# A change to a kernel

A Trainium2 kernel in raw Bass. Each change is traced through the code before it is run; then its result is given, and at the end why.

## The inputs

From the reference program:

~~~python
D_MODEL = 1024
BATCH = 1
SEQ = 128
DEPTH = 2
DEC_BATCH = 1
DEC_SEQ = 256
PAST_LEN = 128
GRID_W = 64
Q_BLOCK = 128
RET_CHUNK = 128
ROPE_BASE = 10000.0
EPS = 1e-6
MLA_HEADS = 8
MLA_NOPE = 64
MLA_ROPE = 32
MLA_V = 64
MLA_Q_LORA = 384
MLA_KV_LORA = 256
GQA_HEADS = 8
GQA_KV_HEADS = 2
GQA_HD = 64
RET_HEADS = 4
RET_DK = 64
RET_DV = 128
DIFF_HEADS = 4
DIFF_D = 64
DIFF_DV = 128
N_BRANCH = 4
BRANCH_W = 512
N_EXPERTS = 32
TOP_K = 4
N_GROUPS = 4
TOPK_GROUPS = 2
EXPERT_FF = 256
SHARED_FF = 256
ROUTE_SCALE = 2.5
IN_COLS = (MLA_Q_LORA + MLA_KV_LORA + MLA_ROPE
           + (GQA_HEADS + 2 * GQA_KV_HEADS) * GQA_HD
           + RET_HEADS * (2 * RET_DK + 2 * RET_DV)
           + DIFF_HEADS * (4 * DIFF_D + DIFF_DV)
           + N_BRANCH * D_MODEL)
kernel_name = "hybrid_diffusion_prefix_trunk_step"
~~~

The reference program's inputs, by name, type and shape:

~~~text
x_prompt: float32 [1, 128, 1024]
x_sample: float32 [1, 256, 1024]
cache_mla_ckv: float32 [1, 2, 128, 256]
cache_mla_kpe: float32 [1, 2, 128, 32]
cache_gqa_k: float32 [1, 2, 128, 2, 64]
cache_gqa_v: float32 [1, 2, 128, 2, 64]
cache_diff_k: float32 [1, 2, 128, 4, 2, 64]
cache_diff_v: float32 [1, 2, 128, 4, 128]
state_ret: float32 [1, 2, 2, 4, 64, 128]
c: float32 [1, 1024]
c_ctx: float32 [1024]
w_mod: float32 [2, 1024, 6144]
b_mod: float32 [2, 6144]
g_pre1: float32 [2, 1024]
g_post1: float32 [2, 1024]
g_pre2: float32 [2, 1024]
g_post2: float32 [2, 1024]
w_in: float32 [2, 1024, 8608]
g_mla_q: float32 [2, 384]
w_mla_uq: float32 [2, 384, 768]
g_mla_kv: float32 [2, 256]
w_mla_ukv: float32 [2, 256, 1024]
g_gqa_q: float32 [2, 64]
g_gqa_k: float32 [2, 64]
ret_decay: float32 [2, 2, 4]
g_ret: float32 [2, 512]
diff_lambda: float32 [2, 4, 64]
g_diff: float32 [2, 128]
w_br: float32 [2, 4, 512, 1024]
w_out: float32 [2, 1024, 1024]
w_router: float32 [2, 1024, 32]
b_router: float32 [2, 32]
w_exp_gu: float32 [2, 32, 1024, 512]
w_exp_down: float32 [2, 32, 256, 1024]
w_sh_gu: float32 [2, 1024, 512]
w_sh_down: float32 [2, 256, 1024]
~~~

## The kernel

This version passes the check below. Parts that the changes do not touch are left out, as marked.

~~~python
import math
from contextlib import ExitStack
import numpy as np
import concourse.bass as bass
from concourse import mybir
P = 128
D = 1024
KD = D // P
T = 3
DEPTH = 2
F32 = mybir.dt.float32
U32 = mybir.dt.uint32
# ... lines 13 to 17 left out
C = 512
Q_LORA, KV_LORA, M_ROPE, M_NOPE, M_V, M_HEADS = 384, 256, 32, 64, 64, 8
M_HD = M_NOPE + M_ROPE
HALF = M_HEADS // 2
HD, G_HEADS, G_KV = 64, 8, 2
R_HEADS, R_DK, R_DV = 4, 64, 128
F_HEADS, F_DV = 4, 128
NE, TOPK, NG, TOPG, FF = 32, 4, 4, 2, 256
# ... lines 26 to 29 left out
SEG = {}
# ... lines 31 to 36 left out
ZC = _at
SEGS = list(SEG)
Z_CQ, Z_CKV, Z_KPE = 0, Q_LORA, Q_LORA + KV_LORA
Z_GQ, Z_GK = SEG["gq"][0], SEG["gkv"][0]
# ... lines 41 to 54 left out
K_ID, K_DF, K_DB, K_MF, K_MB, K_C64 = 0, 128, 256, 384, 512, 640
# ... lines 56 to 89 left out
        self.number, self.taker, self.rank, self.banks, self.before = {}, {}, {}, {}, {}
        self.taken = {"act": 0, "dve": 0}
        self.last = {}
    def add(self, key, taker, bank=None):
        assert key not in self.number
        self.number[key] = len(self.number)
        self.taker[key] = taker
        self.taken[taker] += 1
        self.rank[key] = self.taken[taker]
        self.banks[key] = self.number[key] % 8 if bank is None else bank
        self.before[key] = self.last.get(self.banks[key])
        self.last[self.banks[key]] = key
    def filled(self, key):
        return self.number[key] + 1
    def bank(self, key):
        return self.banks[key]
# ... lines 106 to 111 left out
def plan_jobs():
    jobs = PsumJobs()
# ... lines 114 to 187 left out
            jobs.add(("out", c, t), "act")
    for k in range(KD):
        jobs.add(("h2", k), "act")
    for t in range(T):
# ... lines 192 to 203 stand in the diff
    for i in range(2):
        for h in range(2):
            jobs.add(("xt", i, h), ("act", "dve")[h], BANK_XT + h)
    jobs.add(("gu", 0), "dve", BANK_GU)
# ... lines 208 to 211 left out
NT = NE + MORE + 1
BANK_XT, BANK_GU, BANK_AT, BANK_Y = 0, 2, 4, 5
STEP = (("xt0", "act"), ("xt1", "dve"), ("gu", "dve"), ("aT", "act"), ("y0", "act"), ("y1", "dve"))
TURN_JOBS, TURN_TAKEN = 2 * len(STEP), 6
JOBS = plan_jobs()
SLOTS = 3
SLOT = KD * C
RAW, HIGHS = 4, 2
PIECE = 4 * C
SPLITS = [("z", s, h) for s in SEGS for h in range(2)]
# ... lines 222 to 225 left out
SPLITS, PIECES = SPLITS + _gates + _out, PIECES + _gates + _out
OUT_PIECES = len(SPLITS) - len(_out)
PIECE_AT = {key: i for i, key in enumerate(PIECES)}
# ... lines 229 to 237 left out
def trunk(nc, a):
    J = JOBS
    with ExitStack() as ctx:
        def sb(name, n, parts=P):
            return ctx.enter_context(nc.sbuf_tensor(name, [parts, n], F32))
        def sb_twice(name, n):
            at = -(-nc.sbuf_base // 32) * 32
# ... lines 245 to 248 left out
        zf = sb("zf", 13824)
# ... lines 250 to 269 left out
        vm = sb("vm", 4 * M_HEADS * M_V)
# ... lines 271 to 284 left out
        psum = ctx.enter_context(nc.psum_tensor("psum", [P, 8, C], F32))
# ... lines 286 to 298 left out
        S = dict(zip(names + landed_names, sems))
# ... lines 300 to 305 left out
        def cview(at, n):
            return const[:, at:at + n]
        ident = cview(K_ID, P)
        xv = x[:, :].rearrange("p (t n) -> p t n", t=T)
        hTv = hT[:, :].rearrange("p (k n) -> p k n", k=KD)
# ... lines 311 to 319 left out
        qTv = qT[:, :].rearrange("p (s b n) -> p s b n", s=2, b=4)
        kTv = kT[:, :].rearrange("p (s b n) -> p s b n", s=2, b=4)
# ... lines 322 to 327 left out
        kfb = km[:, :].rearrange("p (t h f d) -> p t h f d", t=T, h=R_HEADS, f=2)
# ... lines 329 to 344 left out
        gtmp = kTv[:, 1, 3]
# ... lines 346 to 348 left out
        m_row = z[:, :, Z_M:Z_M + D]
        acc = zf[:, 0:3 * D].rearrange("p (t n) -> p t n", t=T)
        xn2 = zf[:, 3 * D:6 * D].rearrange("p (t n) -> p t n", t=T)
# ... lines 352 to 357 stand in the diff
        xg = zf[:, 7680:9728].rearrange("p (s n) -> p s n", s=2)
        xT = zf[:, 9728:11776].rearrange("p (s k n) -> p s k n", s=2, k=KD)
        yrow = zf[:, 11776:13824].rearrange("p (s n) -> p s n", s=2)
        ybuf = zf[:, 7680:13824].rearrange("p (s n) -> p s n", s=6)
        slot_f, weight, slot_u = vm[:, 1024:1036], vm[:, 1036:1048], vm[:, 1048:1060].bitcast(U32)
        token_f, token_u = vm[:, 1060:1063], vm[:, 1063:1066].bitcast(U32)
        tokens = vm[:, 1068:1068 + NT].bitcast(U32)
        index = vm[:, 1120:1122].bitcast(U32)
        expert_f, expert_u = vm[:, 1124:1124 + NT], vm[:, 1172:1172 + NT].bitcast(U32)
        turns_f, turns_u = vm[:, 1220:1221], vm[:, 1221:1222].bitcast(U32)
        ones = vm[:, 1232:1360]
        iota = const[:, K_IOTA:K_IOTA + NE]
        earlier = vm[:, 0:RANK_COLS]
        before = earlier.rearrange("p (i j) -> p i j", i=NE)
        rt = Pb[:, :].rearrange("p (s t e) -> p s t e", s=12, t=T)
        R_EXP, R_SC, R_SEL, R_RANK, R_COMB, R_MSEL, R_TOP, R_GRP, R_POS, R_SLOT, R_TMP, R_ROW = range(12)
        def mod_weights(m):
            at = m % SLOTS * SLOT
            return W[:, at:at + SLOT].rearrange("p (k n) -> p k n", k=KD)
        def piece_size(key):
            return {"uq": (3, HALF * M_HD), "ukv": (2, C)}.get(key[0], (4, SEG[key[1]][1] if key[0] == "z" else C))
        def piece(key, tensor=W):
            k, n = piece_size(key)
            at = PIECE_AT[key] % RAW * PIECE
            return tensor[:, at:at + k * n].rearrange("p (k n) -> p k n", k=k)
        def high(j, tensor=Wr):
            k, n = piece_size(SPLITS[j])
            at = (RAW + j % HIGHS) * PIECE
# ... lines 386 to 390 left out
        def expert_gu(s):
            return W[:, s * SLOT:(s + 1) * SLOT].rearrange("p (k n) -> p k n", k=KD)
        def expert_dn(s):
            return W[:, 2 * SLOT + s * SLOT // 2:2 * SLOT + (s + 1) * SLOT // 2].rearrange("p (k n) -> p k n", k=2)
# ... lines 395 to 398 left out
        def filled(key):
            return S["psum_filled"], J.filled(key)
        def emptied(key):
            return S["act_emptied" if J.taker[key] == "act" else "dve_emptied"], J.rank[key]
        def bank(key, n=C, parts=slice(0, P)):
            return psum[parts, J.bank(key), 0:n]
# ... lines 405 to 412 left out
        def in_turn(turn, e, name):
            order = [(i, n) for i in range(2) for n, _ in STEP]
            at = order.index((e, name))
# ... lines 416 to 432 left out
            def link(ins):
                n[0] += 1
                ins.then_inc(sem, 1)
                eng.wait_ge(sem, n[0])
# ... lines 437 to 452 left out
        def keys_of(t):
            return (0,) if t == 0 else (1, 2, 3)
        def queries(g, h, t):
            if g in ("ma", "mb"):
                return qTv[0:M_HD, 0 if g == "ma" else 1, h, t * P:(t + 1) * P]
            return qTv[64 * (h % 2):64 * (h % 2) + 64, 0, h // 2, t * P:(t + 1) * P]
        def keys(g, h, t):
            cols = slice(0, P) if t == 0 else slice(P, 4 * P)
            if g in ("ma", "mb"):
                return kTv[0:M_HD, 0 if g == "ma" else 1, h, cols]
            return kTv[64 * (h % 2):64 * (h % 2) + 64, 0, h // (G_HEADS // G_KV), cols]
# ... lines 464 to 476 left out
        with nc.Block() as block:
# ... lines 478 to 486 left out
            def _(act):
                act.wait_ge(silc_in, 32)
                nc.scalar.activation(silT[:, :], silT[:, :], ACT.Silu).then_inc(silc_ready, 1)
                act.wait_ge(silc_ready, 1)
                act.wait_ge(zeros_ready, 1)
                act.dma_start(a["y_slots"].rearrange("(p i) n -> p i n", i=NT)[:, NE:, :],
                              vm[:, None, 0:D].to_broadcast([P, NT - NE, D])).then_inc(zeros_out, 16)
            @block.vector
            def _(dve):
                nc.vector.memset(vm[:, 0:D], 0.0).then_inc(zeros_ready, 1)
        with nc.Fori(0, DEPTH) as l:
            with nc.Block() as block:
                @block.sync
                def _(sp):
                    for m in range(12):
                        if m >= SLOTS:
                            sp.wait_ge(*filled(("mod", m - SLOTS)))
                        sp.dma_start(mod_weights(m), rows(a["w_mod"], l)[:, m * C:(m + 1) * C].rearrange("(k p) n -> p k n", p=P)
                                     ).then_inc(landed(("mod", m))[0], 16)
                    def source(key):
# ... lines 507 to 510 left out
                        half = slice(key[-1] * 4 * P, (key[-1] + 1) * 4 * P)
                        if kind == "z":
                            at, n = SEG[key[1]]
                            return rows(a["w_in"], l)[half, at:at + n]
                        if kind == "gl":
                            at = ZC + key[1] * D + c * C
# ... lines 517 to 520 left out
                    for i, key in enumerate(PIECES):
                        sp.wait_ge(*(piece_used(PIECES[i - RAW]) if i >= RAW else filled(("mod", 9 + i // 2))))
                        sp.dma_start(piece(key), source(key).rearrange("(k p) n -> p k n", p=P)).then_inc(landed(key)[0], 16)
                    def load_gate_up(s, src):
                        sp.dma_start(expert_gu(s), src.rearrange("(k p) n -> p k n", p=P)).then_inc(S[f"gu_landed{s}"], 16)
# ... lines 526 to 543 left out
                    def write_rows(turn, e, less=(0, 0)):
# ... lines 545 to 548 left out
                        dst = a["y_slots"].rearrange("(p i) n -> p i n", i=NT)[:, bass.ds(turn * 2 + e, 1), :].rearrange("p o n -> p (o n)")
# ... lines 550 to 568 left out
                def _(pool):
# ... lines 570 to 596 left out
                    for kt in range(4):
                        src = tile_rows(c_gk, Z_GK, G_KV * HD, kt).rearrange("p (k d) -> p k d", d=HD)
# ... lines 599 to 675 left out
                def _(act):
# ... lines 677 to 690 left out
                    for buf, name in ((c_ckv, "cache_mla_ckv"), (c_kpe, "cache_mla_kpe"), (c_gk, "cache_gqa_k"),
                                      (c_gv, "cache_gqa_v"), (c_dk, "cache_diff_k"), (c_dv, "cache_diff_v")):
                        src = a[name][0][bass.ds(l, 1)]
                        src = src.rearrange({3: "o s n -> (o s) n", 4: "o s k d -> (o s) (k d)",
                                             5: "o s h c d -> (o s) (h c d)"}[len(a[name].shape) - 1])
                        dma(buf[:, :], src)
                    for r in range(2):
                        src = a["state_ret"][0][bass.ds(l, 1)].rearrange("o r h k v -> (o r) k h v")[r]
# ... lines 699 to 741 left out
                    def empty_z(s, t):
                        at, n = SEG[s]
# ... lines 744 to 746 left out
                    for j in range(Z_PIECES):
                        _, s, half = SPLITS[j]
# ... lines 749 to 757 left out
                    def softmax_maps(g):
                        m = MAPS[g]
                        for i in range(len(m) + 3):
                            if i < len(m):
# ... lines 762 to 768 left out
                                nc.scalar.activation(Pb[:, (i % 3) * 384:(i % 3) * 384 + n], bank(("S",) + key, n), ACT.Exp,
                                                     bias=nmax[:, i % 4:i % 4 + 1], scale=1.0,
                                                     accum_out=rsum[:, i % 4:i % 4 + 1]).then_inc(S["act_emptied"], 1)
                            if 2 <= i < len(m) + 2 and J.taker[("PT",) + m[i - 2]] == "act":
                                empty_turned(i - 2, m)
                    def empty_turned(i, m):
# ... lines 775 to 779 left out
                        nc.scalar.activation(PTb[:, (i % 2) * 384:(i % 2) * 384 + n], bank(key, n),
                                             ACT.Copy).then_inc(S["act_emptied"], 1)
                    for c, g in enumerate(("ma", "mb")):
                        for t in range(T):
# ... lines 784 to 786 left out
                            nc.scalar.activation(qmv[:, t], bank(("qm", c, t), 384).rearrange("p (h d) -> p h d", h=HALF),
                                                 ACT.Copy).then_inc(S["act_emptied"], 1)
                        for h in range(HALF):
# ... lines 790 to 792 left out
                            nc.scalar.activation(qTv[0:M_HD, c, h, :], bank(("mqT", c, h), 384, slice(0, M_HD)), ACT.Copy,
                                                 scale=M_HD ** -0.5).then_inc(S["act_emptied"], 1)
                        softmax_maps(g)
                    for b in range(4):
                        act.wait_ge(*filled(("gqT", b)))
                        nc.scalar.activation(qTv[:, 0, b, :], bank(("gqT", b), 384), ACT.Copy,
                                             scale=HD ** -0.5).then_inc(S["act_emptied"], 1)
# ... lines 800 to 805 left out
                    for b in range(4):
                        act.wait_ge(*filled(("dqT", b)))
                        nc.scalar.activation(qTv[:, 1, b, :], bank(("dqT", b), 384), ACT.Copy,
                                             scale=HD ** -0.5).then_inc(S["act_emptied"], 1)
                    m = MAPS["d"]
                    for i in range(len(m) + 2):
                        if i < len(m):
                            n = P * len(keys_of(m[i][2]))
                            for w in range(2):
# ... lines 815 to 821 left out
                                nc.scalar.activation(Pb[:, s * 384:s * 384 + n], bank((("S1", "S2")[w],) + m[i], n), ACT.Exp,
                                                     bias=nmax[:, r:r + 1], scale=1.0,
                                                     accum_out=rsum[:, r:r + 1]).then_inc(S["act_emptied"], 1)
                        if 1 <= i < len(m) + 1:
                            empty_turned(i - 1, m)
                        if i >= 2:
# ... lines 828 to 831 left out
                            if i >= 4:
                                act.wait_ge(S["act_emptied"], J.rank[("O",) + m[i - 4]])
                            nc.scalar.activation(c_ckv[:, (i % 2) * F_DV:(i % 2 + 1) * F_DV], bank(("O",) + key, F_DV), ACT.Square,
                                                 accum_out=stat[:, 12 + t * 4 + h:13 + t * 4 + h]).then_inc(S["act_emptied"], 1)
                    for j in range(Z_PIECES, Z_PIECES + HIGHS):
                        split_high(j)
                    for b in range(2):
                        act.wait_ge(*filled(("rqT", b)))
                        nc.scalar.activation(qTv[:, 0, b, :], bank(("rqT", b), 384), ACT.Copy).then_inc(S["act_emptied"], 1)
                    for b in range(2):
                        act.wait_ge(*filled(("rkT", b)))
                        nc.scalar.activation(qTv[:, 0, 2 + b, :], bank(("rkT", b), 384), ACT.Copy).then_inc(S["act_emptied"], 1)
                    for h in range(R_HEADS):
                        act.wait_ge(*filled(("qfbT", h)))
                        nc.scalar.activation(qfbT[:, h, :], bank(("qfbT", h), 384), ACT.Copy).then_inc(S["act_emptied"], 1)
                    for t in range(T):
                        act.wait_ge(*filled(("R", t)))
# ... lines 849 to 852 left out
                        ins.then_inc(S["act_emptied"], 1)
# ... lines 854 to 861 left out
                    def gate(n, c, t):
# ... lines 863 to 866 left out
                        nc.scalar.activation(gs[i % 4], bank(("gl", n, c, t)), ACT.Sigmoid).then_inc(S["act_emptied"], 1)
                    for j in range(Z_PIECES, OUT_PIECES):
                        kind, n, c, half = SPLITS[j]
                        if (kind, c, half) == ("gl", 0, 0):
                            for k in range(4):
                                act.wait_ge(*filled(("oT", n, k)))
                                nc.scalar.activation(oT_split[0][:, k], bank(("oT", n, k), 384), ACT.Copy).then_inc(S["oT_high"], 1)
# ... lines 874 to 879 left out
                    for k in range(KD):
                        act.wait_ge(*filled(("mgT", k)))
                        nc.scalar.activation(merged_split[0][:, k], bank(("mgT", k), 384), ACT.Copy).then_inc(S["mgT_high"], 1)
                    def empty_out(c, t):
                        act.wait_ge(*filled(("out", c, t)))
                        nc.scalar.activation(m_row[:, t, c * C:(c + 1) * C], bank(("out", c, t)), ACT.Copy).then_inc(S["act_emptied"], 1)
                    for j in range(OUT_PIECES, len(SPLITS)):
                        _, c, half = SPLITS[j]
# ... lines 888 to 901 left out
                    for t in range(T):
                        act.wait_ge(*filled(("hrow", t, 1)))
                        nc.scalar.activation(xn2[:, t, C:], bank(("hrow", t, 1)), ACT.Copy).then_inc(S["act_emptied"], 1)
                    act.wait_ge(*filled(("route",)))
                    nc.scalar.activation(rt[:, R_EXP], bank(("route",), T * NE).rearrange("p (t e) -> p t e", t=T), ACT.Exp,
                                         scale=-1.0).then_inc(S["act_emptied"], 1)
                    act.dma_start(a["slot_tokens"].rearrange("(p i) o -> p (i o)", i=NT), a["no_tokens"]).then_inc(S["table_reset"], 16)
                    for t in range(T):
# ... lines 910 to 923 stand in the diff
                    act.wait_ge(*filled(("gu", 0)))
                    nc.scalar.activation(silu[:, 0, :], psum[:, BANK_GU, 0:FF], ACT.Silu).then_inc(S["silu_ready"], 1)
                    turns = turns_of(act)
                    def steps(turn, last=False):
                        for e in range(2):
                            less = LESS["filled"][e] if last else 0
                            if not last:
                                act.wait_ge(*job_filled(turn, e, "xt0"))
                                nc.scalar.activation(xT[:, e, 0:4].rearrange("p k n -> p (k n)"), psum[:, BANK_XT, :],
                                                     ACT.Copy).then_inc(S["act_emptied"], 1)
                            if not (last and e == 1):
                                act.wait_ge(*job_filled(turn, e, "gu", 2 if last else 0))
                                nc.scalar.activation(silu[:, 1 - e, :], psum[:, BANK_GU + 1 - e, 0:FF], ACT.Silu).then_inc(S["silu_ready"], 1)
                            act.wait_ge(*job_filled(turn, e, "aT", less))
                            nc.scalar.activation(aT[:, e].rearrange("p f n -> p (f n)"), psum[:, BANK_AT, 0:FF],
                                                 ACT.Copy).then_inc(S["act_emptied"], 1)
                            act.wait_ge(*job_filled(turn, e, "y0", less))
                            act.wait_ge(S[f"y_written{e}"], turn * 16 + 16)
                            nc.scalar.activation(yrow[:, e, 0:C], psum[:, BANK_Y, :], ACT.Copy).then_inc(S["act_emptied"], 1)
# ... lines 943 to 949 left out
                def _(dve):
# ... lines 951 to 959 left out
                    def empty(key, dst, src):
                        dve.wait_ge(*filled(key))
                        V.tensor_copy(dst, src).then_inc(S["dve_emptied"], 1)
# ... lines 963 to 989 left out
                    for m in range(12):
                        dve.wait_ge(*filled(("mod", m)))
                        cols = modrow[:, m * C:(m + 1) * C]
                        V.tensor_tensor(cols, cols, bank(("mod", m), C, slice(0, 2)), ALU.add).then_inc(S["dve_emptied"], 1)
# ... lines 994 to 1033 left out
                    def norm_low_rank(c):
                        at, n, g, done = ((Z_CQ, Q_LORA, "q", "cq_ready"), (Z_CKV, KV_LORA, "kv", "ckv_ready"))[c]
# ... lines 1036 to 1063 left out
                    for kt in range(4):
                        src = c_kpe[:, :] if kt == 1 else z[:, (0, None, 1, 2)[kt], Z_KPE:Z_KPE + M_ROPE]
# ... lines 1066 to 1098 left out
                            V.tensor_copy(vmv[:, kt, c * HALF:(c + 1) * HALF, :], both[:, :, M_NOPE:]).then_inc(S["dve_emptied"], 1)
# ... lines 1100 to 1114 left out
                    for dst, at, q in ((qfb, Z_RQ, 0), (kfb, Z_RK, 2)):
                        src = z[:, :, at:at + R_HEADS * R_DK].rearrange("p t (h d) -> p t h d", h=R_HEADS)
# ... lines 1117 to 1149 left out
                    dve.wait_ge(*filled(("KV", 1)))
                    V.tensor_tensor(state2[0:64], state1[0:64], psum[0:64, J.bank(("KV", 1)), :].rearrange("p (h v) -> p h v", h=R_HEADS),
                                    ALU.add).then_inc(S["dve_emptied"], 1)
                    dve.wait_ge(*filled(("KV", 2)))
                    V.tensor_tensor(state1[64:128], state1[64:128], psum[64:128, J.bank(("KV", 2)), :].rearrange("p (h v) -> p h v", h=R_HEADS),
                                    ALU.add).then_inc(S["dve_emptied"], 1)
                    dve.wait_ge(*emptied(("KV", 2)))
                    V.tensor_copy(state1[0:64], state0v[0:64]).then_inc(S["state_ready"], 1)
                    for t in range(T):
                        for odd in range(2):
                            key = ("A", t, odd)
                            dve.wait_ge(*filled(key))
                            V.tensor_tensor(AT[t][:, odd::2], bank(key, 2 * P).rearrange("p (h n) -> p h n", h=2), mask[:, odd::2],
                                            ALU.mult).then_inc(S["dve_emptied"], 1)
                    split_activations(h_split_gates, 2)
                    dve.wait_ge(*emptied(("R", T - 1)))
# ... lines 1166 to 1170 left out
                    def merge(n, c, t):
                        i = GATES.index((n, c, t))
                        dst = merged[:, t, c * C:(c + 1) * C]
                        dve.wait_ge(*emptied(("gl", n, c, t)))
                        dve.wait_ge(*filled(("br", n, c, t)))
                        V.tensor_tensor(dst if n == 0 else gtmp, bank(("br", n, c, t)), gs[i % 4],
                                        ALU.mult).then_inc(S["dve_emptied"], 1)
# ... lines 1178 to 1180 left out
                    for j in range(Z_PIECES, OUT_PIECES):
                        kind, n, c, half = SPLITS[j]
                        if (kind, c, half) == ("gl", 0, 0):
                            for k in range(4):
                                dve.wait_ge(S["oT_high"], 4 * n + k + 1)
                                V.tensor_tensor(oT_split[1][:, k], bank(("oT", n, k), 384), oT_split[0][:, k].bitcast(F32),
                                                ALU.subtract).then_inc(S["dve_emptied"], 1)
# ... lines 1188 to 1194 left out
                    for k in range(KD):
                        dve.wait_ge(S["mgT_high"], k + 1)
                        V.tensor_tensor(merged_split[1][:, k], bank(("mgT", k), 384), merged_split[0][:, k].bitcast(F32),
                                        ALU.subtract).then_inc(S["dve_emptied"], 1)
# ... lines 1199 to 1220 left out
                    dve.wait_ge(*emptied(("route",)))
# ... lines 1222 to 1257 left out
                    chosen = rt[:, R_TOP]
                    V.tensor_scalar(chosen, rt[:, R_RANK], float(TOPK), None, ALU.is_lt).then_inc(S["chosen_ready"], 1)
                    dve.wait_ge(S["chosen_ready"], 1)
                    link(V.tensor_tensor(rt[:, R_COMB], rt[:, R_SC], chosen, ALU.mult))
                    link(V.tensor_reduce(mu[:, 0:3], rt[:, R_COMB], AX, ALU.add))
                    link(V.reciprocal(mu[:, 0:3], mu[:, 0:3]))
                    link(V.scalar_tensor_tensor(rt[:, R_COMB], rt[:, R_COMB], ROUTE_SCALE,
                                                mu[:, 0:3, None].to_broadcast([P, T, NE]), ALU.mult, ALU.mult))
# ... lines 1266 to 1278 stand in the diff
                    dve.wait_ge(*filled(("place",)))
                    link(V.tensor_scalar(pos, counts[:, 0:T], -1.0, None, ALU.add))
                    link(V.tensor_scalar(row_base, counts[:, T], float(2 * P), None, ALU.is_gt))
                    V.scalar_tensor_tensor(row_more, counts[:, T], float(P), row_base, ALU.is_gt, ALU.add).then_inc(S["dve_emptied"], 1)
                    dve.wait_ge(*emptied(("place",)))
                    link(V.tensor_tensor_scan(row_end, row_more, row_more, 0.0, ALU.add, ALU.max))
                    link(V.tensor_tensor(row_base, row_end, row_more, ALU.subtract))
                    q1, q2 = rt[:, R_GRP], rt[:, R_EXP]
                    link(V.tensor_scalar(q1, pos, float(P), None, ALU.is_ge))
                    link(V.tensor_scalar(q2, pos, float(2 * P), None, ALU.is_ge))
                    link(V.scalar_tensor_tensor(slot, pos, float(NT), iota[:, None, :].to_broadcast([P, T, NE]), ALU.mult, ALU.add))
                    link(V.scalar_tensor_tensor(rt[:, R_SEL, 0], row_base, float(NE - P * NT), iota, ALU.add, ALU.subtract))
                    link(V.tensor_tensor(tmp, q1, rt[:, R_SEL, 0:1].to_broadcast([P, T, NE]), ALU.mult))
# ... lines 1292 to 1298 left out
                    for src, dst in ((slot, slot_f), (rt[:, R_COMB], weight)):
                        link(V.tensor_tensor(val, hot, src[:, :, None, :].to_broadcast([P, T, TOPK, NE]), ALU.mult))
                        link(V.tensor_reduce(dst.rearrange("p (t k) -> p t k", t=T), val, AX, ALU.add))
                    for t in range(T):
                        ins = V.tensor_scalar(token_f[:, t:t + 1], const[:, K_POS + 3:K_POS + 4], float(t * P), None, ALU.add)
# ... lines 1304 to 1309 stand in the diff
                    j = iota[:, 0:MORE + 1, None].to_broadcast(shape)
                    link(V.tensor_tensor(within, row_base[:, None, :].to_broadcast(shape), j, ALU.is_le))
                    link(V.tensor_tensor(below, row_end[:, None, :].to_broadcast(shape), j, ALU.is_gt))
                    link(V.tensor_tensor(within, within, below, ALU.mult))
                    link(V.tensor_tensor(within, within, iota[:, None, :].to_broadcast(shape), ALU.mult))
                    link(V.tensor_copy(expert_f[:, 0:NE], iota))
                    link(V.tensor_reduce(expert_f[:, NE:NT], within, AX, ALU.add))
                    link(V.tensor_scalar(tmp[:, 0, 0:6], iota[:, 0:12:2], row_end[:, NE - 1:NE], None, ALU.is_lt))
                    link(V.tensor_reduce(turns_f, tmp[:, 0, 0:6], AX, ALU.add))
# ... lines 1319 to 1326 stand in the diff
                    product(BANK_GU, 0, T + 1)
                    turns = turns_of(dve)
                    def steps(turn, last=False):
                        for e in range(2):
                            less = LESS["filled"][e] if last else 0
                            if not last:
                                dve.wait_ge(*job_filled(turn, e, "xt1"))
                                V.tensor_copy(xT[:, e, 4:8].rearrange("p k n -> p (k n)"), psum[:, BANK_XT + 1, :]).then_inc(S["dve_emptied"], 1)
# ... lines 1335 to 1338 left out
                            V.tensor_copy(yrow[:, e, C:], psum[:, BANK_Y + 1, :]).then_inc(S["dve_emptied"], 1)
# ... lines 1340 to 1342 left out
                    for i in range(T * TOPK):
                        dve.wait_ge(S[f"y_landed{i % 6}"], 16 * (i // 6 + 1))
                        V.scalar_tensor_tensor(acc[:, i // TOPK], ybuf[:, i % 6], weight[:, i:i + 1], acc[:, i // TOPK], ALU.mult,
                                               ALU.add).then_inc(S["summed"], 1)
                        dve.wait_ge(S["summed"], i + 1)
                    residual(acc, 1, 5)
                @block.tensor
                def _(pe):
# ... lines 1351 to 1357 stand in the diff
                    def turn_rows(key, sources, n=P):
                        bank_free(key)
                        for i, src in enumerate(sources):
                            ins = nc.tensor.transpose(psum[0:n, J.bank(key), i * P:(i + 1) * P], src, ident)
# ... lines 1362 to 1374 stand in the diff
                        for k in range(KD):
                            col = (q * KD + k) * 2
                            ins = nc.tensor.transpose(psum[:, J.bank(("modT",)), col:col + 2], modrow[:, at + k * P:at + (k + 1) * P],
                                                      const[0:2, K_ID:K_ID + 2])
                    ins.then_inc(S["psum_filled"], 1)
# ... lines 1380 to 1382 left out
                    pe.wait_ge(*emptied(("h1", KD - 1)))
                    def project_split(j, src, k0):
# ... lines 1385 to 1389 left out
                        for t in range(T):
# ... lines 1391 to 1397 left out
                            if last:
                                ins.then_inc(S["psum_filled"], 1)
# ... lines 1400 to 1411 left out
                    def softmax_maps(g):
                        m = MAPS[g]
                        for i in range(len(m) + 3):
# ... lines 1415 to 1421 stand in the diff
                                base = (j % 3) * 384
                                turn_rows(("PT",) + m[j], [Pb[:, base + b * P:base + (b + 1) * P] for b in range(len(keys_of(m[j][2])))])
                            if i >= 3:
                                weigh_values(m[i - 3], (i - 3) % 2)
                    def weigh_values(mp, s):
                        key = ("O",) + mp
# ... lines 1428 to 1434 stand in the diff
                        if c == 0:
                            pe.wait_ge(*emptied(("cqT", 2)))
                        pe.wait_ge(*landed(("uq", c)))
# ... lines 1438 to 1471 left out
                    for i in range(len(m) + 2):
                        if i < len(m):
                            _, h, t = m[i]
                            cols = slice(0, P) if t == 0 else slice(P, 4 * P)
                            for s in range(2):
# ... lines 1477 to 1483 stand in the diff
                            pe.wait_ge(S["pd_ready"], j + 1)
                            base = (j % 2) * 384
                            turn_rows(("PT",) + m[j], [Pb[:, base + b * P:base + (b + 1) * P] for b in range(len(keys_of(m[j][2])))])
# ... lines 1487 to 1495 left out
                    def retained(t, h):
                        return z[:, t, Z_RV + h * R_DV:Z_RV + (h + 1) * R_DV]
                    def part(key, h):
                        return psum[:, J.bank(key), h * P:(h + 1) * P]
# ... lines 1500 to 1506 stand in the diff
                        for odd in range(2):
                            key = ("A", t, odd)
# ... lines 1509 to 1515 stand in the diff
                    for t in range(T):
                        bank_free(("R", t))
                        pe.wait_ge(*emptied(("A", t, 1)))
                        for h in range(R_HEADS):
# ... lines 1520 to 1526 stand in the diff
                            pe.wait_ge(S["head_normed"], n - 1)
                        for k in range(4):
                            turn_rows(("oT", n, k), [z[:, t, OUT_COLS[n] + k * P:OUT_COLS[n] + (k + 1) * P] for t in range(T)])
                        pe.wait_ge(S["h_split"], 2)
                        for c in range(2):
                            for half in range(2):
# ... lines 1533 to 1538 left out
                    pe.wait_ge(*emptied(("mgT", KD - 1)))
# ... lines 1540 to 1542 left out
                    for k in range(KD):
                        turn_rows(("h2", k), [xn2[:, t, k * P:(k + 1) * P] for t in range(T)])
                    pe.wait_ge(*emptied(("h2", KD - 1)))
                    for t in range(T):
                        for c in range(2):
# ... lines 1548 to 1598 stand in the diff
                        for h in range(2):
                            bank_free(("xt", i, h))
                        turn_gathered(i)
                    pe.wait_ge(*emptied(("xt", 0, 0)))
# ... lines 1603 to 1606 left out
                    pe.wait_ge(S["act_emptied"], J.taken["act"])
                    pe.wait_ge(S["dve_emptied"], J.taken["dve"])
                    turns = turns_of(pe)
                    def steps(turn, last=False):
                        for e in range(2):
# ... lines 1612 to 1619 left out
                            if not (last and e == 1):
                                if last:
                                    pe.wait_ge(*job_emptied(*before, "xt0"))
                                    pe.wait_ge(*job_emptied(*before, "xt1"))
                                pe.wait_ge(S[f"gu_landed{1 - e}"], turn * 16 + 32)
# ... lines 1625 to 1637 stand in the diff
            nc.gpsimd.dma_reset(range(sems[0].num, sems[-1].num + 1))
            nc.gpsimd.sem_clear(range(sems[0].num, sems[-1].num + 1))
            nc.all_engine_barrier()
        with nc.Block() as block:
# ... lines 1642 to 1654 left out
def kernel(**inputs):
# ... lines 1656 to 1661 left out
    arrays.update(consts=consts, earlier=earlier, lam_init=lam_init, no_tokens=no_tokens)
# ... lines 1663 to 1665 left out
    a["y_slots"] = nc.dram_tensor("y_slots", (P * NT, D), F32, kind="Internal").ap()
# ... lines 1667 to 1671 left out
~~~

## The check

Each version is built for the chip and then run in the instruction-level simulator with its race detector on. The run must end, and the outputs must be finite and agree with the reference within bounds. A version can fail by a data race, a semaphore race, a deadlock, NaN or inf, wrong values, a read of memory that it has not written, or a refusal by the build. The simulator fills memory that was never written with NaN and refuses most reads of bytes that still belong to an earlier tile.

## Change 1, to the kernel above

~~~diff
--- before.py
+++ after.py
@@ -192,12 +192,10 @@
         for c in range(2):
             jobs.add(("hrow", t, c), "act" if c else "dve")
     jobs.add(("route",), "act")
-    jobs.add(("gu", "s", 0), "dve")
     for t in range(T):
-        if t == T - 1:
-            jobs.add(("place",), "dve")
-        if t + 1 < T:
-            jobs.add(("gu", "s", t + 1), "dve")
+        jobs.add(("gu", "s", t), "dve")
+    jobs.add(("place",), "dve")
+    for t in range(T):
         jobs.add(("aT", "s", t), "act")
         jobs.add(("y", "s", t, 0), "dve")
         jobs.add(("y", "s", t, 1), "dve")
@@ -352,6 +350,8 @@
         av = zf[:, 6144:6656].rearrange("p (s n) -> p s n", s=2)
         silu = zf[:, 6656:7168].rearrange("p (s n) -> p s n", s=2)
         aT = zf[:, 7168:7680].rearrange("p (s f n) -> p s f n", s=2, f=2)
+        shared = zf[:, 6144:6912].rearrange("p (t n) -> p t n", t=T)
+        shared_T = zf[:, 6912:7680].rearrange("p (t f n) -> p t f n", t=T, f=2)
         cmp1 = zf[:, 7680:10752].rearrange("p (t i j) -> p t i j", t=T, i=NE)
         cmp2 = zf[:, 10752:13824].rearrange("p (t i j) -> p t i j", t=T, i=NE)
         cmpj = zf[:, 7680:10752].rearrange("p (t n) -> p t n", t=T)
@@ -910,14 +910,13 @@
                         act.wait_ge(*emptied(("hrow", t, 0)))
                         act.wait_ge(*emptied(("hrow", t, 1)))
                         act.dma_start(a["token_rows"][t * P:(t + 1) * P, :], xn2[:, t, :]).then_inc(S["rows_out"], 16)
-                    for t in range(T + 1):
-                        if t < T:
-                            act.wait_ge(*filled(("gu", "s", t)))
-                            nc.scalar.activation(silu[:, t % 2, :], bank(("gu", "s", t), FF), ACT.Silu).then_inc(S["silu_ready"], 1)
-                        if t:
-                            act.wait_ge(*filled(("aT", "s", t - 1)))
-                            nc.scalar.activation(aT[:, (t - 1) % 2].rearrange("p f n -> p (f n)"), bank(("aT", "s", t - 1), FF),
-                                                 ACT.Copy).then_inc(S["act_emptied"], 1)
+                    for t in range(T):
+                        act.wait_ge(*filled(("gu", "s", t)))
+                        nc.scalar.activation(shared[:, t], bank(("gu", "s", t), FF), ACT.Silu).then_inc(S["silu_ready"], 1)
+                    for t in range(T):
+                        act.wait_ge(*filled(("aT", "s", t)))
+                        nc.scalar.activation(shared_T[:, t].rearrange("p f n -> p (f n)"), bank(("aT", "s", t), FF),
+                                             ACT.Copy).then_inc(S["act_emptied"], 1)
                     for i in range(2):
                         act.wait_ge(*filled(("xt", i, 0)))
                         nc.scalar.activation(xT[:, i, 0:4].rearrange("p k n -> p (k n)"), psum[:, BANK_XT, :], ACT.Copy).then_inc(S["act_emptied"], 1)
@@ -1266,13 +1265,6 @@
                     def product(gu, s, n):
                         dve.wait_ge(S["silu_ready"], n)
                         V.tensor_tensor(av[:, s], psum[:, gu, FF:2 * FF], silu[:, s], ALU.mult).then_inc(S["dve_emptied"], 1)
-                    product(J.bank(("gu", "s", 0)), 0, 1)
-                    product(J.bank(("gu", "s", 1)), 1, 2)
-                    for c in range(2):
-                        empty(("y", "s", 0, c), acc[:, 0, c * C:(c + 1) * C], bank(("y", "s", 0, c)))
-                    product(J.bank(("gu", "s", 2)), 0, 3)
-                    for c in range(2):
-                        empty(("y", "s", 1, c), acc[:, 1, c * C:(c + 1) * C], bank(("y", "s", 1, c)))
                     counts = bank(("place",), (T + 1) * NE).rearrange("p (t e) -> p t e", t=T + 1)
                     row_more, row_base, row_end = (rt[:, R_ROW, i] for i in range(3))
                     pos, slot, tmp = rt[:, R_POS], rt[:, R_SLOT], rt[:, R_TMP]
@@ -1304,6 +1296,9 @@
                     link(ins)
                     V.tensor_copy(token_u, token_f)
                     V.tensor_copy(slot_u, slot_f).then_inc(S["slots_ready"], 1)
+                    for t in range(T):
+                        dve.wait_ge(S["silu_ready"], t + 1)
+                        V.tensor_tensor(shared[:, t], bank(("gu", "s", t))[:, FF:2 * FF], shared[:, t], ALU.mult).then_inc(S["dve_emptied"], 1)
                     within = zf[:, 12800:12800 + NE * (MORE + 1)].rearrange("p (j e) -> p j e", e=NE)
                     below = zf[:, 13312:13312 + NE * (MORE + 1)].rearrange("p (j e) -> p j e", e=NE)
                     shape = [P, MORE + 1, NE]
@@ -1319,8 +1314,9 @@
                     link(V.tensor_scalar(turns_f, turns_f, float(NE // 2), None, ALU.add))
                     V.tensor_copy(expert_u, expert_f)
                     V.tensor_copy(turns_u, turns_f).then_inc(S["tables_ready"], 1)
-                    for c in range(2):
-                        empty(("y", "s", 2, c), acc[:, 2, c * C:(c + 1) * C], bank(("y", "s", 2, c)))
+                    for t in range(T):
+                        for c in range(2):
+                            empty(("y", "s", t, c), acc[:, t, c * C:(c + 1) * C], bank(("y", "s", t, c)))
                     dve.wait_ge(S["tables_ready"], 1)
                     for i in range(2):
                         empty(("xt", i, 1), xT[:, i, 4:8].rearrange("p k n -> p (k n)"), psum[:, BANK_XT + 1, :])
@@ -1351,7 +1347,7 @@
                     def bank_free(key):
                         if J.before[key] is not None:
                             pe.wait_ge(*emptied(J.before[key]))
-                    def multiply(key, dst, pairs):
+                    def multiply(dst, pairs):
                         for i, (lhsT, rhs) in enumerate(pairs):
                             ins = nc.tensor.matmul(dst, lhsT, rhs, start=(i == 0), stop=(i == len(pairs) - 1))
                         return ins
@@ -1362,13 +1358,13 @@
                         ins.then_inc(S["psum_filled"], 1)
                     def project(key, t, w, at, n, k_tiles, src=hTv):
                         bank_free(key)
-                        multiply(key, bank(key, n), [(src[:, k, t * P:(t + 1) * P], w[:, k, at:at + n])
+                        multiply(bank(key, n), [(src[:, k, t * P:(t + 1) * P], w[:, k, at:at + n])
                                                      for k in range(k_tiles)]).then_inc(S["psum_filled"], 1)
                     for m in range(12):
                         pe.wait_ge(*landed(("mod", m)))
                         w = mod_weights(m)
                         bank_free(("mod", m))
-                        multiply(("mod", m), bank(("mod", m), C, slice(0, 2)),
+                        multiply(bank(("mod", m), C, slice(0, 2)),
                                  [(silTv[:, k, :], w[:, k, :]) for k in range(KD)]).then_inc(S["psum_filled"], 1)
                     pe.wait_ge(*emptied(("mod", 11)))
                     for q, at in enumerate((0, D, 3 * D, 4 * D)):
@@ -1415,7 +1411,7 @@
                             if i < len(m):
                                 key = ("S",) + m[i]
                                 bank_free(key)
-                                multiply(key, bank(key, P * len(keys_of(m[i][2]))), [(queries(*m[i]), keys(*m[i]))]).then_inc(S["psum_filled"], 1)
+                                multiply(bank(key, P * len(keys_of(m[i][2]))), [(queries(*m[i]), keys(*m[i]))]).then_inc(S["psum_filled"], 1)
                             if 2 <= i < len(m) + 2:
                                 j = i - 2
                                 pe.wait_ge(*emptied(("S",) + m[j]))
@@ -1428,7 +1424,7 @@
                         g, h, t = mp
                         bank_free(key)
                         pe.wait_ge(*emptied(("PT",) + mp))
-                        multiply(key, bank(key, F_DV if g == "d" else HD),
+                        multiply(bank(key, F_DV if g == "d" else HD),
                                  [(PTb[:, s * 384 + b * P:s * 384 + (b + 1) * P], values(g, h, kt))
                                   for b, kt in enumerate(keys_of(t))]).then_inc(S["psum_filled"], 1)
                     for c, g in enumerate(("ma", "mb")):
@@ -1477,7 +1473,7 @@
                                 half = slice(64 * s, 64 * s + 64)
                                 key = (("S1", "S2")[s],) + m[i]
                                 bank_free(key)
-                                multiply(key, bank(key, P * len(keys_of(t))), [(qTv[half, 1, h, t * P:(t + 1) * P], kTv[half, 1, h, cols])]
+                                multiply(bank(key, P * len(keys_of(t))), [(qTv[half, 1, h, t * P:(t + 1) * P], kTv[half, 1, h, cols])]
                                          ).then_inc(S["psum_filled"], 1)
                         if 1 <= i < len(m) + 1:
                             j = i - 1
@@ -1500,7 +1496,7 @@
                     for t in range(T):
                         bank_free(("KV", t))
                         for h in range(R_HEADS):
-                            ins = multiply(("KV", t), part(("KV", t), h), [(kfb[:, t, h].rearrange("p f d -> p (f d)"), retained(t, h))])
+                            ins = multiply(part(("KV", t), h), [(kfb[:, t, h].rearrange("p f d -> p (f d)"), retained(t, h))])
                         ins.then_inc(S["psum_filled"], 1)
                     pe.wait_ge(*emptied(("rkT", 1)))
                     for t in range(T):
@@ -1509,7 +1505,7 @@
                             bank_free(key)
                             for pair in range(2):
                                 half, cols = slice(64 * odd, 64 * odd + 64), slice(t * P, (t + 1) * P)
-                                ins = multiply(key, part(key, pair), [(qTv[half, 0, 2 + pair, cols], qTv[half, 0, pair, cols])])
+                                ins = multiply(part(key, pair), [(qTv[half, 0, 2 + pair, cols], qTv[half, 0, pair, cols])])
                             ins.then_inc(S["psum_filled"], 1)
                     pe.wait_ge(*emptied(("qfbT", R_HEADS - 1)))
                     pe.wait_ge(S["state_ready"], 1)
@@ -1520,7 +1516,7 @@
                             pairs = [(AT[t][:, h, :], retained(t, h))]
                             if t:
                                 pairs.append((qfbT[:, h, t * P:(t + 1) * P], (state1, state2)[t - 1][:, h, :]))
-                            ins = multiply(("R", t), part(("R", t), h), pairs)
+                            ins = multiply(part(("R", t), h), pairs)
                         ins.then_inc(S["psum_filled"], 1)
                     for n in range(NBR):
                         if n >= 2:
@@ -1548,51 +1544,47 @@
                             turn_rows(("hrow", t, c), [hTv[:, 4 * c + k, t * P:(t + 1) * P] for k in range(4)])
                     bank_free(("route",))
                     for t in range(T):
-                        ins = multiply(("route",), psum[:, J.bank(("route",)), t * NE:(t + 1) * NE],
+                        ins = multiply(psum[:, J.bank(("route",)), t * NE:(t + 1) * NE],
                                        [(hTv[:, k, t * P:(t + 1) * P], wr[:, k * NE:(k + 1) * NE]) for k in range(KD)])
                     ins.then_inc(S["psum_filled"], 1)
-                    def turn_product(dst, s):
+                    def turn_product(dst, product):
                         for f in range(2):
-                            ins = nc.tensor.transpose(psum[:, dst, f * P:(f + 1) * P], av[:, s, f * P:(f + 1) * P], ident)
+                            ins = nc.tensor.transpose(psum[:, dst, f * P:(f + 1) * P], product[:, f * P:(f + 1) * P], ident)
                         ins.then_inc(S["psum_filled"], 1)
-                    def down(dst, s, w, c):
-                        multiply(None, psum[:, dst, :], [(aT[:, s, f, :], expert_dn(w)[:, f, c * C:(c + 1) * C]) for f in range(2)]
-                                 ).then_inc(S["psum_filled"], 1)
-                    def shared_gate_up(t):
-                        bank_free(("gu", "s", t))
-                        multiply(None, bank(("gu", "s", t)), [(hTv[:, k, t * P:(t + 1) * P], expert_gu(1)[:, k, :]) for k in range(KD)]
+                    def down(dst, turned, w, c):
+                        multiply(psum[:, dst, :], [(turned[:, f, :], expert_dn(w)[:, f, c * C:(c + 1) * C]) for f in range(2)]
                                  ).then_inc(S["psum_filled"], 1)
                     pe.wait_ge(S["gu_landed1"], 16)
-                    shared_gate_up(0)
+                    for t in range(T):
+                        bank_free(("gu", "s", t))
+                        multiply(bank(("gu", "s", t)), [(hTv[:, k, t * P:(t + 1) * P], expert_gu(1)[:, k, :]) for k in range(KD)]
+                                 ).then_inc(S["psum_filled"], 1)
+                    pe.wait_ge(S["chosen_ready"], 1)
+                    pe.wait_ge(S["ones_ready"], 1)
+                    bank_free(("place",))
+                    chosen = rt[:, R_TOP]
+                    for q in range(T + 1):
+                        pairs = [(ones, chosen[:, b, :]) for b in range(min(q, T))]
+                        if q < T:
+                            pairs.append((cview(K_MF, P), chosen[:, q, :]))
+                        ins = multiply(psum[:, J.bank(("place",)), q * NE:(q + 1) * NE], pairs)
+                    ins.then_inc(S["psum_filled"], 1)
                     pe.wait_ge(S["dn_landed1"], 16)
                     for t in range(T):
-                        if t == T - 1:
-                            pe.wait_ge(S["chosen_ready"], 1)
-                            pe.wait_ge(S["ones_ready"], 1)
-                            bank_free(("place",))
-                            chosen = rt[:, R_TOP]
-                            for q in range(T + 1):
-                                pairs = [(ones, chosen[:, b, :]) for b in range(min(q, T))]
-                                if q < T:
-                                    pairs.append((cview(K_MF, P), chosen[:, q, :]))
-                                ins = multiply(None, psum[:, J.bank(("place",)), q * NE:(q + 1) * NE], pairs)
-                            ins.then_inc(S["psum_filled"], 1)
-                        if t + 1 < T:
-                            shared_gate_up(t + 1)
                         pe.wait_ge(*emptied(("gu", "s", t)))
                         bank_free(("aT", "s", t))
-                        turn_product(J.bank(("aT", "s", t)), t % 2)
+                        turn_product(J.bank(("aT", "s", t)), shared[:, t])
                         pe.wait_ge(*emptied(("aT", "s", t)))
                         for c in range(2):
                             bank_free(("y", "s", t, c))
-                            down(J.bank(("y", "s", t, c)), t % 2, 1, c)
+                            down(J.bank(("y", "s", t, c)), shared_T[:, t], 1, c)
                     def turn_gathered(s):
                         for h in range(2):
                             for k in range(4):
                                 ins = nc.tensor.transpose(psum[:, BANK_XT + h, k * P:(k + 1) * P], xg[:, s, (4 * h + k) * P:(4 * h + k + 1) * P], ident)
                             ins.then_inc(S["psum_filled"], 1)
                     def gate_up(s):
-                        multiply(None, psum[:, BANK_GU + s, :], [(xT[:, s, k, :], expert_gu(s)[:, k, :]) for k in range(KD)]
+                        multiply(psum[:, BANK_GU + s, :], [(xT[:, s, k, :], expert_gu(s)[:, k, :]) for k in range(KD)]
                                  ).then_inc(S["psum_filled"], 1)
                     for i in range(2):
                         pe.wait_ge(S[f"x_landed{i}"], 16)
@@ -1625,13 +1617,13 @@
                                 gate_up(1 - e)
                             pe.wait_ge(*job_emptied(*before, "gu", gone))
                             pe.wait_ge(*job_emptied(*before, "aT", gone))
-                            turn_product(BANK_AT, e)
+                            turn_product(BANK_AT, av[:, e])
                             pe.wait_ge(*job_emptied(turn, e, "aT", less["act"]))
                             pe.wait_ge(S[f"dn_landed{e}"], turn * 16 + 16 * (e + 1))
                             pe.wait_ge(*job_emptied(*before, "y0", gone))
-                            down(BANK_Y, e, e, 0)
+                            down(BANK_Y, aT[:, e], e, 0)
                             pe.wait_ge(*job_emptied(*before, "y1", gone))
-                            down(BANK_Y + 1, e, e, 1)
+                            down(BANK_Y + 1, aT[:, e], e, 1)
                     with pe.Fori(0, turns - 1) as turn:
                         steps(turn)
                     steps(turns - 1, last=True)
~~~

### Trace

1. The diff by hunk.
- `plan_jobs`: the order becomes gu s0, s1, s2, `("place",)`, then aT and y per t. This alters numbers, banks and the `dve_emptied` ranks.
- New views `shared` = `zf[6144:6912]` and `shared_T` = `zf[6912:7680]`, laid over `av`, `silu` and `aT`.
- ScalarE: three Silu into `shared[:, t]` (`silu_ready`), then three copies into `shared_T[:, t]` (`act_emptied`).
- VectorE: the products for gu s0, s1, s2 and the empties of y s0, s1 ahead of the place block are removed.
- VectorE: three in-place products on `shared[:, t]` are added after the `slots_ready` copy.
- VectorE: all six y empties into `acc` come after `tables_ready`.
- TensorE: `multiply` loses its unused `key` argument in every call.
- TensorE: the three gate-up matmuls run first, then place, then the aT/y loop. `turn_product` and `down` take operands.
- Expert loop: passes `av[:, e]` and `aT[:, e]`, the same bytes as before.

2. Shapes. `shared`: 768 / 3 = 256 = FF per t. `shared_T`: 768 / (3 x 2) = 128 per (t, f), so `turned[:, f, :]` is [128, 128]. `bank(("gu","s",t))[:, FF:2*FF]` is columns 256 to 512 of a 512-wide bank. The product has one PSUM input and one SBUF input, within the limit of one PSUM tensor input that the Trainium skill's PSUM page sets. Both views end at 7680, inside `zf`, with no growth.

3. Job numbers. Let r be the number of `("route",)`. Then gu s0, s1, s2 = r+1, r+2, r+3, place = r+4, aT0 = r+5, y00 = r+6, y01 = r+7, aT1 = r+8, y10 = r+9, y11 = r+10, aT2 = r+11, y20 = r+12, y21 = r+13. TensorE increments `psum_filled` in that order: three gu, place, then aT, y, y per t. The `filled` counts match the issue order.

Banks are number % 8, so aT1 follows route, y10 follows gu s0, y11 gu s1, aT2 gu s2, y20 place and y21 aT0.

4. VectorE ranks. Let d be the `dve_emptied` count before these jobs. `add` gives rank by order of addition: gu s0 = d+1, gu s1 = d+2, gu s2 = d+3, place = d+4, y00 = d+5 through y21 = d+10. `emptied(key)` returns `J.rank[key]`.

In the passing code the order was gu s0, gu s1, y00, y01, gu s2, y10, y11, place, y20, y21. That comes from the old loop: t=0 adds gu s1, aT0, y0; t=1 adds gu s2, aT1, y1; t=2 adds place first. The removed VectorE block followed the same order, so program order and rank agreed.

5. VectorE program order after the change. The removed block held seven increments of `dve_emptied` ahead of the place block. The printed stream now runs:
- `dve.wait_ge(*filled(("place",)))`
- two linked `tensor_scalar` ops
- `V.scalar_tensor_tensor(row_more, ...).then_inc(S["dve_emptied"], 1)`
- `dve.wait_ge(*emptied(("place",)))`

The gu products are inserted after `V.tensor_copy(slot_u, slot_f).then_inc(S["slots_ready"], 1)`, some twenty lines below that wait. So the first increment after d comes from the place block, and the counter reaches d+1.

6. Can the wait for place be met? It asks `dve_emptied >= d+4`. At that point the counter is d+1. The increments that would give d+2, d+3 and d+4 are the three products `V.tensor_tensor(shared[:, t], ...)`. They sit on VectorE's own stream, behind the wait.

Is there another source? Every printed `then_inc(S["dve_emptied"], 1)` is on a `V.` instruction. Lines 1222 to 1257 are left out, but they are unchanged. In the passing code gu s0 had rank d+1 and was the first increment after them, so they add nothing past d. The diff hunk at 1266 to 1278 is printed in full. The wait stays at d+1 against d+4 for ever, on the first layer `l = 0`.

7. Does VectorE reach that wait? It needs `filled(("place",))` = r+5. TensorE's gu matmuls wait on `gu_landed1` and on `bank_free`, whose predecessors r-7, r-6 and r-5 are ("h2", 7), hrow(0,0) and hrow(0,1), all emptied earlier. Place waits on `chosen_ready`, which VectorE increments before the place block, on `ones_ready`, and on hrow(1,0) emptied. None of these depends on the products, so place fills and the wait of step 6 is reached.

8. What does TensorE do with the stray increment? At t=0, `pe.wait_ge(*emptied(("gu","s",0)))` asks d+1, which the place block supplies. TensorE then transposes `shared[:, 0]` into bank r+5, before the product has run. Is that read ordered after ScalarE's Silu write of `shared[:, 0]`? The Silu increments `silu_ready`. The wait `dve.wait_ge(S["silu_ready"], t + 1)` lies behind the stall. TensorE's own waits here are `dve_emptied` d+1 and `bank_free(("aT","s",0))`, whose predecessor is r-3 = hrow(1,1). ScalarE empties that one before the Silu in its program. The printed lines give no chain from the Silu to the transpose, so the pair is unordered by semaphores. In time, the Silu runs long before, while VectorE works through routing. The detector may report this pair before the stall is declared.

9. How far TensorE gets. ScalarE copies aT0 into `shared_T[:, 0]` and increments `act_emptied`. Then y00 and y01 fill banks r+6 and r+7, after hrow(2,0) and hrow(2,1). At t=1, `emptied(("gu","s",1))` asks d+2, which never comes. ScalarE then stops at `filled(("aT","s",1))`. VectorE, TensorE and ScalarE are all held by the wait of step 6.

10. The overlay on `av`, `silu` and `aT`. `shared[:, 2]` covers 6656 to 6912, which is `silu[:, 0]`, and `shared_T[:, 0]` covers `silu[:, 1]`. The later write `silu[:, 0, :]` follows `filled(("gu", 0))`, a TensorE job issued after the transpose of `shared[:, 2]`. The Trainium skill's TensorE page states that matmuls start and end in program order, so that write is ordered. These accesses lie past the stall in any case.

The `silu_ready` count is three from the new loop, so `product(BANK_GU, 0, T + 1)` still asks 4.

11. Weighing. The deadlock of step 6 is certain on every schedule: VectorE waits for d+4 on a counter that only its own later instructions raise above d+1. The unordered Silu write and transpose read of step 8 are executed before the run comes to a full stop, so a race report there is a real competitor. It depends on how the detector treats that pair, and on whether the stall is found before the run. A semaphore complaint on d+1 is less likely, since a single engine makes every increment in order. The forecast is a failure, most likely the hang at `dve.wait_ge(*emptied(("place",)))`.

Verdict before the run: it deadlocks (chance of passing: 2 in 100).

### Result

The version failed with a data race.

~~~text
RaceCondition: Single-core race (core 0)
READ(zf) without proper synchronization with prior op WRITE(zf) which is Activation instruction #415, but this READ is only synchronized with Activation instructions through #410.
Prior Instruction I-2127 : ACT Activation wait:S[psum_filled]>=406 out=[dt.float32@zf_set+6144:[[13824, 128], [1, 256]]] in=[dt.float32@psum_set+2560:[[4096, 128], [1, 256]], 0, 1, 0] func=ActivationFunctionType.Silu  update:S[silu_ready]++1
Current Instruction I-6957 :  PE Matmult wait:S[act_emptied]>=231 out=[dt.float32@psum_set+512:[[4096, 128], [1, 128]]] in=[dt.float32@const_set:[[1060, 128], [1, 128]], dt.float32@zf_set+6144:[[13824, 128], [1, 128]]] start_tensor_calc=True stop_tensor_calc=True is_transpose=True tile_size=(128, 128) tile_position=(0, 0) 
~~~

## Trying a fix

Step 8 found this pair: I-2127 is the Silu write at `zf_set+6144`, `shared[:, 0]`, and I-6957 the transpose reading it. Its root is step 5's misordered ranks. The three products must precede the place increment on VectorE, so that rank d+1 carries the `silu_ready` wait.

~~~diff
--- before.py
+++ after.py
@@ -1266,4 +1266,7 @@
                         dve.wait_ge(S["silu_ready"], n)
                         V.tensor_tensor(av[:, s], psum[:, gu, FF:2 * FF], silu[:, s], ALU.mult).then_inc(S["dve_emptied"], 1)
+                    for t in range(T):
+                        dve.wait_ge(S["silu_ready"], t + 1)
+                        V.tensor_tensor(shared[:, t], bank(("gu", "s", t))[:, FF:2 * FF], shared[:, t], ALU.mult).then_inc(S["dve_emptied"], 1)
                     counts = bank(("place",), (T + 1) * NE).rearrange("p (t e) -> p t e", t=T + 1)
                     row_more, row_base, row_end = (rt[:, R_ROW, i] for i in range(3))
@@ -1297,7 +1300,4 @@
                     V.tensor_copy(token_u, token_f)
                     V.tensor_copy(slot_u, slot_f).then_inc(S["slots_ready"], 1)
-                    for t in range(T):
-                        dve.wait_ge(S["silu_ready"], t + 1)
-                        V.tensor_tensor(shared[:, t], bank(("gu", "s", t))[:, FF:2 * FF], shared[:, t], ALU.mult).then_inc(S["dve_emptied"], 1)
                     within = zf[:, 12800:12800 + NE * (MORE + 1)].rearrange("p (j e) -> p j e", e=NE)
                     below = zf[:, 13312:13312 + NE * (MORE + 1)].rearrange("p (j e) -> p j e", e=NE)
~~~

The products now supply d+1 to d+3 and the place block d+4, matching `plan_jobs`, so both the transpose race and the wait on place should go. The gate-up matmuls and Silus need nothing from the place block, so no cycle appears. The three-slot views, the grouped gate-up matmuls and the late y empties stay. The remaining risk is an overlap with an earlier `zf` user, or an omitted line near the `xt` jobs. Chance of passing: 90 in 100.

The patched version passed the check.

The run confirms that the products in rank order remove the reported race, and the run also ends; it was not run on a chip. The patch cures the fault. It gives up the products' late place after `slots_ready`: the place block now follows all three Silus. "The three products must precede the place increment" is too strong: place could instead be added before the three gu jobs in `plan_jobs`, with TensorE issuing it first.

## Why change 1 failed

The rule comes from the code: `emptied(key)` waits for `J.rank[key]`, the order of `jobs.add`, so such a wait covers its own job only if the first `J.rank[key]` increments of `dve_emptied` include that job's. In the original kernel the wait for `("gu", "s", 0)` was safe because `product(...)`, which waits on `silu_ready`, made the increment it counts. In change 1 the place block makes that increment, with no wait on `silu_ready` before it, so nothing orders the transpose of `shared[:, 0]` after the Silu that writes it.

By the code a chip would be harmed as well: it would transpose data never multiplied, and VectorE would then hang at the place wait (not run).

The trace in hindsight. Step 8 found the reported pair; step 11 ranked it wrongly: "It depends on how the detector treats that pair, and on whether the stall is found before the run." It treated the race report as only possible, though it had the two accesses executed. The printed order shows the pair is met on every schedule: the stray increment stands one line above `dve.wait_ge(*emptied(("place",)))`, so TensorE is released before VectorE stalls, and step 9 itself has TensorE and ScalarE running on past the transpose. The race therefore comes before any full stop. A stall found while building was assumed possible with nothing printed to support it; the message shows the kernel built and ran.

Step 8's remark "In time, the Silu runs long before" softened the finding, but the message objects to missing synchronization, not to timing. Step 2's "Both views end at 7680" is false: `shared` ends at 6912 and only `shared_T` ends at 7680; both still lie inside `zf`, so nothing turned on it. Steps 3 to 7 hold. The deadlock of step 6 follows from the code; no run showed it, and the patched version removes it together with the race.

To carry over. When a change reorders jobs whose waits are counts on a shared semaphore, list each engine's increments in program order against the planned ranks. Where they disagree, follow every wait that the misplaced increment releases early, and rank an unordered access it frees ahead of a stall that comes later.
